# A change to a kernel

A Trainium2 kernel in raw Bass. Each change is traced through the code before it is run; then its result is given, and at the end why.

## The inputs

From the reference program:

~~~python
D_MODEL = 1024
BATCH = 1
SEQ = 256
DEPTH = 2
CHUNK = 64
Q_BLOCK = 128
N_A_LAYERS = DEPTH // 2
N_B_LAYERS = DEPTH - N_A_LAYERS
DIFF_HEADS = 8
DIFF_HEAD_DIM = D_MODEL // (2 * DIFF_HEADS)
DIFF_V_DIM = 2 * DIFF_HEAD_DIM
SB_HEADS = 16
SB_HEAD_DIM = D_MODEL // SB_HEADS
PEER_HEADS = 8
PEER_N_KEYS = 128
PEER_N_EXPERTS = PEER_N_KEYS * PEER_N_KEYS
PEER_TOPK = 16
PEER_QUERY_DIM = 128
PEER_HALF = PEER_QUERY_DIM // 2
PEER_TOKEN_BLOCK = 128
ROPE_THETA = 10000.0
LN_EPS = 1e-5
RMS_EPS = 1e-5
DEEPNORM_ALPHA = (2.0 * DEPTH) ** 0.25
DEEPNORM_BETA = (8.0 * DEPTH) ** -0.25
N_A_LAYERS_2 = DEPTH // 2
N_B_LAYERS_2 = DEPTH - N_A_LAYERS_2
D_FF = 2816
RMS_EPS_2 = 1e-6
RWKV_HEAD = 64
RWKV_HEADS = D_MODEL // RWKV_HEAD
DECAY_LORA = 64
AAA_LORA = 64
GATE_LORA = 128
GN_EPS = 64e-5
ATT_HEAD = 64
Q_HEADS = D_MODEL // ATT_HEAD
KV_HEADS = 4
GROUP = Q_HEADS // KV_HEADS
WINDOW = 128
BLOCK = 128
KV_WIDTH = KV_HEADS * ATT_HEAD
MASK_VALUE = -1e30
def setup_inputs(seed=0):
    out = dict(first_inputs(seed))
    for name, value in second_inputs(seed + 1).items():
        if name != "x":
            out[name + "_2"] = value
    return out
def setup_inputs(seed=0):
    import zlib
    import numpy as np
    out = dict(_drawn_inputs(seed))
    spreads = {}
    factors = {'subln_g_a': 2.849, 'rwkv_w1_2': 8.0, 'rwkv_w2_2': 8.0, 'attn_b_q_2': 7.433}
    for name, (base, spread) in spreads.items():
        noise = np.random.default_rng([zlib.crc32(name.encode()), seed]).standard_normal(out[name].shape)
        drawn = base * np.exp(spread * noise) if base else spread * noise
        out[name] = __import__('jax').numpy.asarray(drawn.astype(out[name].dtype))
    for name, factor in factors.items():
        out[name] = (out[name] * factor).astype(out[name].dtype)
    return out
~~~

## The kernel

This version passes the check below. Parts that the changes do not touch are left out, as marked.

~~~python
from contextlib import ExitStack
import math
import numpy as np
import concourse.bass as bass
from concourse import mybir
from concourse.alu_op_type import AluOpType as ALU
ACT = mybir.ActivationFunctionType
AX = mybir.AxisListType.X
F32 = mybir.dt.float32
R32 = mybir.dt.float32r
U32 = mybir.dt.uint32
P = 128
SEQ, D = 256, 1024
TB = SEQ // P
KT = D // P
# ... lines 16 to 19 left out
HD = 64
DIFF_HEADS, HEADS = 8, 16
# ... lines 22 to 26 left out
LEVELS = 7
# ... lines 28 to 40 left out
for _l in range(2):
    for _s in (1, 3, 5):
        ROWS[f"post{_l}{_s}"] = len(ROWS)
for _s in ("gn_g", "gn_b", "b_o", "pre00", "pre02", "pre04", "pre10", "pre12", "pre14", "kv_g"):
# ... lines 45 to 51 stand in the diff
def constants():
    c = np.zeros((P, N_CN), np.float32)
    def put(name, a):
        o, n = CN[name]
        c[:, o:o + n] = np.asarray(a, np.float32).reshape(P, n)
    pos = np.arange(SEQ, dtype=np.float32)
    inv = (np.float32(10000.0) ** (-np.arange(0, HD, 2, dtype=np.float32) / np.float32(HD))).astype(np.float32)
    ang = pos[:, None] * inv[None, :]
    cos, sin = np.cos(ang), np.sin(ang)
    by_part = lambda a: a.reshape(TB, P, -1).transpose(1, 0, 2)
    put("cos", by_part(np.concatenate([cos, cos], 1)))
    put("sin", by_part(np.concatenate([-sin, sin], 1)))
    t, k = np.arange(SEQ)[:, None], np.arange(SEQ)[None, :]
    put("diff_mask", by_part(np.where(k // 64 <= t // 64, 0.0, -1e30)))
    put("sb_mask", by_part(np.where(k < t, 0.0, -1e30)))
# ... lines 67 to 74 stand in the diff
        ho[:HD, j, 2 * j] = 1
        ho[HD:, j, 2 * j + 1] = 1
    put("head_ones", ho)
    fixed = np.concatenate([np.eye(P), np.broadcast_to(np.arange(P), (P, P)), np.ones((P, 1))], 1).astype(np.float32)
# ... lines 79 to 82 left out
    def tick(self, event):
        self.n += self.step
        self.at[event] = self.n
        return self.sem
# ... lines 87 to 99 left out
def bcast(ap, axis, n):
    a = ap.unsqueeze(axis)
    shape = list(a.shape)
    shape[axis] = n
    return a.broadcast_to(shape)
# ... lines 105 to 110 left out
    for tb in range(TB):
# ... lines 112 to 120 left out
N_HOT, BY_ACT = 4, 3
# ... lines 122 to 126 left out
def piece_list(dram):
    out, begin = [], {}
    cols = lambda a, lo=0, hi=None: [a[i] for i in range(lo, hi if hi is not None else a.shape[0])]
    def rows(a, block=0):
# ... lines 131 to 169 left out
def place(nc, ctx):
    t = Names()
    def sb(c, name, shape, dt=F32):
        return c.enter_context(nc.sbuf_tensor(name, shape, dt))
# ... lines 174 to 176 left out
    t.ident, t.iota, t.ones = t.fixed[:, 0:P], t.fixed[:, P:2 * P], t.fixed[:, 2 * P:]
# ... lines 178 to 183 left out
    t.bank = [ctx.enter_context(nc.psum_tensor(f"bank{i}", [P, HALF], F32)) for i in range(8)]
# ... lines 185 to 216 left out
        d.cos, d.sin, d.mask = sb(c, "cos", [P, 128]), sb(c, "sin", [P, 128]), sb(c, "diff_mask", [P, 512])
# ... lines 218 to 221 left out
        d.qt, d.kt = sb(c, "df_qt", [P, KT, SEQ]), sb(c, "df_kt", [P, KT, SEQ])
# ... lines 223 to 279 left out
    with ExitStack() as ctx1:
        t.rwkv = r = Names()
        full = [P, KT, SEQ]
        with ExitStack() as c:
            r.two_hi, r.two_lo = sb(c, "ri_two_hi", full, R32), sb(c, "ri_two_lo", full, R32)
        r.ar = sb(ctx1, "rw_ar", [P, KT, TB, 2, P])
        r.bt, r.kt = sb(ctx1, "rw_bt", [P, KT, SEQ]), sb(ctx1, "rw_kt", [P, KT, SEQ])
        r.v, r.g = sb(ctx1, "rw_v", [P, TB, D]), sb(ctx1, "rw_g", [P, TB, D])
        r.bonus, r.carry = sb(ctx1, "rw_bonus", [P, TB, HEADS]), sb(ctx1, "rw_carry", [P, KT])
        with ExitStack() as c:
            r.u, r.xm = sb(c, "ri_u", full), [sb(c, f"ri_xm{i}", full) for i in range(2)]
            r.ss = sb(c, "ri_ss", [P, TB, 3])
            r.head_ones = sb(c, "head_ones", [P, 128])
            r.xx, r.r, r.ld = (sb(c, f"ri_{x}", full) for x in ("xx", "r", "ld"))
            r.t, r.dec = sb(c, "ri_t", full), sb(c, "ri_dec", full)
            r.hid = [sb(c, f"ri_hid{i}", [P, SEQ]) for i in range(2)]
            r.g1, r.g2 = sb(c, "ri_g1", [P, KT, P]), sb(c, "ri_g2", [P, D])
            with ExitStack() as c1:
                r.w1, r.a1 = sb(c1, "ri_w1", [P, KT, 64]), sb(c1, "ri_a1", [P, KT, 64])
                r.w2, r.a2 = sb(c1, "ri_w2", [64, D]), sb(c1, "ri_a2", [64, D])
# ... lines 300 to 311 stand in the diff
            t.sum["pre04"] = sum_tiles(c, "pre04", D)
    t.k_sh = sb(ctx, "k_shared", [P, KV_HEADS, SEQ])
    t.v_sh = sb(ctx, "v_shared", [P, TB, KV_HEADS, 2, HD])
# ... lines 315 to 324 left out
        s.mask, s.mask_r = sb(c, "swa_mask", [P, 512]), sb(c, "swa_mask_r", [P, 512], R32)
# ... lines 326 to 337 left out
SIGNALS = {
# ... lines 339 to 374 left out
class Shared:
    def __init__(self, nc, ctx, dram, out):
# ... lines 377 to 385 left out
        made = {n: Signal(ctx.enter_context(nc.semaphore(n))) for n in SIGNALS}
        s.weights_hi, s.weights_lo, s.used = made["weights_hi"], made["weights_lo"], made["used"]
        s.half = made["half"]
# ... lines 389 to 394 left out
        s.state_t, s.state_s, s.state_v = made["state_t"], made["state_s"], made["state_v"]
# ... lines 396 to 412 left out
def keys_before(group):
    return EARLY + group * 7 // 8
STEPS = LEVELS * (HEADS // 4)
# ... lines 416 to 425 stand in the diff
    def __init__(self, shared, e):
        self.k, self.t, self.s, self.e = shared, shared.t, shared.s, e
    def run(self):
# ... lines 429 to 453 left out
    def turn_over(self, n, bank):
        e, ident = self.e, self.t.ident_r
# ... lines 456 to 469 left out
        e, bank = self.e, self.t.bank
# ... lines 471 to 480 left out
    def rows(self, n, banks, xh, xl, first, final):
        for tb in range(TB):
# ... lines 483 to 487 left out
    def last_rows(self, tag, n, banks, parts, ready=None):
        for tb in range(TB):
# ... lines 490 to 495 left out
            if tb == 0:
                last.then_inc(self.s.half.tick(tag), 1)
    def product_out(self, tag, n, banks, xh, xl, first=True):
# ... lines 499 to 507 left out
        for tb in range(TB):
# ... lines 509 to 514 left out
        for tb in range(TB):
# ... lines 516 to 518 left out
        for tb in range(TB):
# ... lines 520 to 535 left out
        for tb in range(TB):
# ... lines 537 to 541 left out
        for bank in banks:
# ... lines 543 to 545 left out
        tb, n, heads = groups[0]
# ... lines 547 to 564 left out
    def diff_scores(self, g):
        e, s, t, d = self.e, self.s, self.t, self.t.diff
        tb, n, heads = DIFF_GROUPS[g]
# ... lines 568 to 570 left out
        banks = [t.bank[4 + 2 * (g % 2) + m] for m in range(2)]
# ... lines 572 to 580 left out
        bank, xh, xl = t.bank, t.xt_hi, t.xt_lo
# ... lines 582 to 619 left out
        for tb in range(TB):
# ... lines 621 to 633 left out
        for tb in range(TB):
# ... lines 635 to 641 left out
        e, s, p, bank = self.e, self.s, self.t.peer[layer], self.t.bank[7]
# ... lines 643 to 648 left out
        bank, xh, xl, tag = t.bank, t.xt_hi, t.xt_lo, ("00", "10")[layer]
# ... lines 650 to 696 left out
    def stick(self):
        e, s, t, k, begin = self.e, self.s, self.t, self.t.stick, self.k.begin
        bank, xh, xl = t.bank, t.xt_hi, t.xt_lo
# ... lines 700 to 711 left out
        for g, step in in_step(len(HEAD_GROUPS), 7):
            tb, n, heads = HEAD_GROUPS[g]
            if step == 0 and g % 2 == 0:
                if g >= 4:
                    e.wait_ge(*s.heads_v(("sk_arg", g - 3)))
                banks = [bank[g % 4], bank[g % 4 + 1]]
# ... lines 718 to 763 left out
        for half in range(2):
# ... lines 765 to 779 left out
    def swa(self):
        e, s, t, w, begin = self.e, self.s, self.t, self.t.swa, self.k.begin
        bank = t.bank
# ... lines 783 to 791 left out
        for g, step in in_step(len(HEAD_GROUPS), 7):
            tb, n, heads = HEAD_GROUPS[g]
            if step == 0 and g % 2 == 0:
                if g >= 4:
                    e.wait_ge(*s.heads_s(("sw_exp", g - 3)))
                banks = [bank[g % 4], bank[g % 4 + 1]]
# ... lines 798 to 819 left out
    def lora_in(self, name, bank, w1, rank, x):
# ... lines 821 to 823 left out
        last.then_inc(self.s.state_t.tick(("lora", name)), 1)
    def lora_out(self, name, n, w2):
# ... lines 826 to 828 left out
        for j in range(KT):
# ... lines 830 to 833 left out
            if j % 2:
                last.then_inc(s.state_t.tick(("lora", name, j)), 1)
    def rwkv(self):
        e, s, t, r, begin = self.e, self.s, self.t, self.t.rwkv, self.k.begin
        bank, xh, xl = t.bank, t.xt_hi, t.xt_lo
# ... lines 839 to 841 left out
        for tb in range(TB):
# ... lines 843 to 870 left out
        for k in range(KT):
            self.rows(n + k, (4, 5, 6, 7), xh[:, k, :], xl[:, k, :], k == 0, k == KT - 1)
            if k == 1:
# ... lines 874 to 878 left out
                last.then_inc(s.state_t.tick(("norms",)), 1)
            elif k == 3:
                e.wait_ge(*s.state_v(("inv_norm",)))
                e.wait_ge(*self.k.loaded("spread"))
                for j in range(KT):
# ... lines 884 to 887 left out
                    last.then_inc(s.state_t.tick(("spread", j)), 1)
# ... lines 889 to 892 left out
            elif k == 5:
                e.wait_ge(*s.state_v(("r_k",)))
                for tb in range(TB):
# ... lines 896 to 898 left out
                    last.then_inc(s.state_t.tick(("bonus", tb)), 1)
            elif k == 6:
                e.wait_ge(*s.state_s(("hid", "g")))
                e.wait_ge(*s.state_s(("bonus", 1)))
                for tb in range(TB):
                    for h in range(2):
                        last = e.matmul(bank[2 * tb + h][:, :], r.hid[0][:, tb * P:(tb + 1) * P],
                                        r.g2[:, h * HALF:(h + 1) * HALF], start=True, stop=True)
                        last.then_inc(s.state_t.tick(("gate", tb, h)), 1)
        self.chunks()
        e.wait_ge(*s.state_s(("y_new", 1, 3)))
# ... lines 910 to 913 left out
    def chunks(self):
        e, s, t, r = self.e, self.s, self.t, self.t.rwkv
        e.wait_ge(*s.state_s(("gate", 1, 1)))
        e.wait_ge(*s.state_v(("inputs",)))
        for tb in range(TB):
            self.grams(tb)
            if tb:
                self.new_state()
            for n in range(STEPS + 3):
                if n >= 3 and n - 3 < STEPS - 4:
                    self.turn_inverse(tb, n - 3)
                if 6 <= n < STEPS + 2:
# ... lines 926 to 1008 stand in the diff
        for w, x in ((0, r.bt), (1, r.kt)):
            for n in range(2):
                bank = t.bank[U_BANKS[2 * w + n]]
                for i in range(4):
                    last = e.transpose(bank[:, i * P:(i + 1) * P], x[:, 4 * n + i, 0:P], t.ident)
                last.then_inc(s.state_t.tick(("nat", w, n)), 1)
    def new_state(self):
# ... lines 1016 to 1022 stand in the diff
            e.matmul(out, nat[:, 0, j, :], uj, start=True, stop=False)
            last = e.matmul(out, nat[:, 1, j, :], r.v[:, 0, j * P:(j + 1) * P], start=False, stop=True)
        last.then_inc(s.state_t.tick(("state",)), 1)
class Scalar:
# ... lines 1027 to 1057 left out
    def pieces_to(self, n):
        e, s = self.e, self.s
        while self.prepared < min(n + 1, len(self.k.pieces)):
# ... lines 1061 to 1065 left out
            e.activation(self.t.hi[m % SPLIT][:, :], self.t.raw[m % RAW][:, :], ACT.Copy).then_inc(
                s.weights_hi.tick(m), 1)
    def turned_hi(self, tag, dst, first_bank=0):
        e, s = self.e, self.s
        for tb in range(TB):
            for n in range(KT // 4):
                wide = self.t.bank[first_bank + 2 * tb + n][:, :].rearrange("p (a t) -> p a t", a=4)
                e.wait_ge(*s.turned((tag, tb, n)))
                e.activation(dst[:, 4 * n:4 * n + 4, tb * P:(tb + 1) * P], wide, ACT.Copy).then_inc(
                    s.turned_hi.tick((tag, tb, n)), 1)
    def turned_copy(self, tag, dst, bank_of, scale, blocks=range(TB)):
        e, s = self.e, self.s
        for tb in blocks:
            for n in range(KT // 4):
                wide = self.t.bank[bank_of(tb, n)][:, :].rearrange("p (a t) -> p a t", a=4)
                e.wait_ge(*s.turned((tag, tb, n)))
                e.activation(dst[:, 4 * n:4 * n + 4, tb * P:(tb + 1) * P], wide, ACT.Copy, scale=scale).then_inc(
# ... lines 1083 to 1091 left out
        for tb in range(TB):
# ... lines 1093 to 1097 left out
    def post_banks(self, tag, n, shared=None):
        e, s = self.e, self.s
        e.preload_act_table_set("sqrt_and_others")
        for tb in range(TB):
            e.wait_ge(*(s.used(self.k.stage_end[tag]) if tb else s.half(tag)))
# ... lines 1103 to 1113 left out
    def norm_row(self, tag, first):
        e, s, t = self.e, self.s, self.t
        for tb in range(TB):
# ... lines 1117 to 1122 left out
        for tb in range(TB):
            self.root((tag, tb), t.rs[:, tb, 2:3])
        e.wait_ge(*s.turned(("row", tag)))
        e.activation(t.rs_row[:, :], t.bank[7][:, 0:SEQ], ACT.Copy).then_inc(s.norm_s.tick(("row", tag)), 1)
# ... lines 1127 to 1129 left out
        for tb in range(TB):
# ... lines 1131 to 1133 left out
    def col(self, n, event, bank, dst, scale=1.0):
# ... lines 1135 to 1146 left out
        tb, n, heads = DIFF_GROUPS[g]
# ... lines 1148 to 1201 left out
        for tb in range(TB):
# ... lines 1203 to 1221 left out
    def copy_gates(self, layer, group):
        e, s, p = self.e, self.s, self.t.peer[layer]
        n_up, t0 = keys_before(group), group * N_HOT
        wide = self.t.bank[group % 4][:, :].rearrange("p (t i) -> p i t", t=N_HOT)
# ... lines 1226 to 1372 left out
    def split(self, name, src, dst):
        e, s = self.e, self.s
        for part in range(2):
            ks = slice(4 * part, 4 * part + 4)
            e.wait_ge(*s.state_v(("part", name, part)))
            e.activation(dst[:, ks, :], src[:, ks, :], ACT.Copy).then_inc(s.state_s.tick(("split", name, part)), 1)
    def lora_hid(self, name, n, bank, rank, f):
        e, s = self.e, self.s
        e.wait_ge(*s.state_t(("lora", name)))
        e.activation(self.t.rwkv.hid[n][0:rank, :], self.t.bank[bank][0:rank, 0:SEQ], f).then_inc(
            s.state_s.tick(("hid", name)), 1)
    def lora_out(self, name, dst, bias):
        e, s = self.e, self.s
        for j in range(KT):
            if j % 2 == 0:
                e.wait_ge(*s.state_t(("lora", name, j + 1)))
            e.activation(dst[:, j, :], self.t.bank[4 + j // 2][:, j % 2 * SEQ:(j % 2 + 1) * SEQ], ACT.Sigmoid,
                         bias=self.k.ch(bias, j)).then_inc(s.state_s.tick(("lora", name, j)), 1)
    def rwkv(self):
# ... lines 1392 to 1395 left out
        for tb in range(TB):
# ... lines 1397 to 1428 left out
        for k in range(KT):
            self.piece(begin["rwkv", "v"] + k)
            if k == 0:
                e.wait_ge(*s.evac(("rw_k", KT - 1)))
                e.wait_ge(*s.state_v(("decays",)))
                e.wait_ge(*s.state_t(("lora", "a", KT - 1)))
# ... lines 1435 to 1439 left out
            elif k == 1:
                e.wait_ge(*s.state_t(("norms",)))
                e.activation(r.inv_norm[:, :], t.bank[0][0:HEADS, 0:SEQ], ACT.Sqrt).then_inc(
# ... lines 1443 to 1445 left out
            elif k == 5:
                for tb in range(TB):
                    e.wait_ge(*s.state_t(("bonus", tb)))
                    e.activation(r.bonus[:, tb, :], t.bank[tb][:, 0:HEADS], ACT.Copy).then_inc(
                        s.state_s.tick(("bonus", tb)), 1)
            elif k == 6:
                e.wait_ge(*s.state_v(("reads",)))
                for tb in range(TB):
                    for h in range(2):
                        e.wait_ge(*s.state_t(("gate", tb, h)))
                        e.activation(r.g[:, tb, h * HALF:(h + 1) * HALF], t.bank[2 * tb + h][:, :],
                                     ACT.Copy).then_inc(s.state_s.tick(("gate", tb, h)), 1)
# ... lines 1458 to 1465 left out
        e.activation(r.z[:, :, :], r.y[:, tb, :].rearrange("p (h i) -> p h i", i=HD), ACT.Square).then_inc(
            s.state_s.tick(("centred", tb)), 1)
    def norm_root(self, tb):
# ... lines 1469 to 1488 stand in the diff
                    self.norm_root(0)
            for name, banks, dst in (("z", Z_BANKS, r.z), ("u", U_BANKS, r.w),
# ... lines 1491 to 1500 stand in the diff
                    for n in range(2):
                        e.wait_ge(*s.state_t(("nat", w, n)))
                        e.activation(nat[:, w, 4 * n:4 * n + 4, :],
                                     t.bank[U_BANKS[2 * w + n]][:, :].rearrange("p (k c) -> p k c", k=4),
                                     ACT.Copy).then_inc(s.state_s.tick(("nat", w, n)), 1)
        self.norm_square(1)
        self.norm_root(1)
class Vector:
# ... lines 1509 to 1540 left out
    def step(self, made):
        made.then_inc(self.s.step_v.tick(None), 1)
# ... lines 1543 to 1555 left out
    def turned_lo(self, tag, hi, lo, first_bank=0):
        e, s = self.e, self.s
        for tb in range(TB):
            for n in range(KT // 4):
                wide = self.t.bank[first_bank + 2 * tb + n][:, :].rearrange("p (a t) -> p a t", a=4)
                h, l = (x[:, 4 * n:4 * n + 4, tb * P:(tb + 1) * P] for x in (hi, lo))
                e.wait_ge(*s.turned_hi((tag, tb, n)))
                e.tensor_tensor(l, wide, h.bitcast(F32), ALU.subtract).then_inc(s.turned_lo.tick((tag, tb, n)), 1)
    def close_first(self, tag, y, tiles, first_bank, turn_bank, turned=None):
        e, s, resid, bank = self.e, self.s, self.t.resid, self.t.bank
        close = tiles.close
        st, mv = close.st, close.mv
        for tb in range(TB):
            e.wait_ge(*(s.used(self.k.stage_end[tag]) if tb else s.half(tag)))
# ... lines 1570 to 1579 left out
            e.tensor_scalar(rstd, rstd, LN_EPS, None, ALU.add).then_inc(s.norm_v.tick(("var", tag, tb)), 1)
# ... lines 1581 to 1585 left out
            e.tensor_scalar(tiles.diag[:, tb, :], self.t.ident, rstd, None, ALU.mult).then_inc(
                s.norm_v.tick(("z", turned or tag, tb)), 1)
        self.turned_lo(turned or tag, self.t.xt_hi, self.t.xt_lo, turn_bank)
    def close_tokens(self, tag, y, tiles, first, turned=None):
        e, s, close = self.e, self.s, tiles.close
        for tb in range(TB):
# ... lines 1592 to 1596 left out
            e.scalar_tensor_tensor(self.t.resid[:, tb, :], y[:, tb, :], rstd, close.b[:, :], ALU.mult,
                                   ALU.add).then_inc(s.norm_v.tick(("r", turned, tb) if turned else ("x", tag, tb)), 1)
        if turned:
            self.norm_diag(turned)
    def inv_rms(self, tag, ss, factor, tb, plain=False):
# ... lines 1602 to 1610 left out
        for tb in range(TB):
# ... lines 1612 to 1614 left out
        for tb in range(TB):
# ... lines 1616 to 1620 left out
        for tb in range(TB):
# ... lines 1622 to 1628 left out
        for tb in range(TB):
# ... lines 1630 to 1635 left out
        for tb in range(TB):
# ... lines 1637 to 1665 left out
        for tb in range(TB):
# ... lines 1667 to 1670 left out
        for tb in range(TB):
# ... lines 1672 to 1676 left out
        for tb in range(TB):
# ... lines 1678 to 1683 left out
        for tb in range(TB):
# ... lines 1685 to 1696 left out
        for tb in range(TB):
# ... lines 1698 to 1764 left out
        tb, n, heads = DIFF_GROUPS[g]
# ... lines 1766 to 1774 left out
    def diff_squares(self, g):
        e, s, d = self.e, self.s, self.t.diff
        tb, n, heads = DIFF_GROUPS[g]
        c, sq, first = len(heads), d.sq[g % 2], tb * DIFF_HEADS + heads[0]
        mine = d.o[:, tb, heads[0] * P:(heads[0] + c) * P]
# ... lines 1780 to 1828 left out
        for tb in range(TB):
# ... lines 1830 to 1857 left out
    def multiply_gates(self, layer, group):
        e, s, p = self.e, self.s, self.t.peer[layer]
        n_up, t0 = keys_before(group), group * N_HOT
        wide = self.t.bank[group % 4][:, :].rearrange("p (t i) -> p i t", t=N_HOT)
# ... lines 1862 to 1864 left out
        for lo, hi, part in ((0, EARLY, p.early), (EARLY, n_up, p.late)):
            if hi > lo:
                mine = part[:, 0:hi - lo, t0:t0 + N_HOT]
# ... lines 1868 to 1873 left out
        last = e.tensor_tensor(row[:, 0:t0], row[:, 0:t0], g[:, 0:t0], ALU.mult)
# ... lines 1875 to 1944 left out
        for tb in range(TB):
# ... lines 1946 to 1989 left out
        for tb in range(TB):
# ... lines 1991 to 2000 left out
        for half in range(2):
# ... lines 2002 to 2005 left out
        for tb in range(TB):
# ... lines 2007 to 2011 left out
    def swa(self):
# ... lines 2013 to 2025 left out
        for g, step in in_step(len(HEAD_GROUPS), 7):
            tb, n, heads = HEAD_GROUPS[g]
            c, st, sg = len(heads), w.st[g % 3], w.s[g % 3]
            mine = slice(heads[0], heads[-1] + 1, 2)
            neg_max, total, sink, inv = (st[:, i, 0:c] for i in range(4))
# ... lines 2031 to 2062 left out
    def rwkv(self):
# ... lines 2064 to 2079 left out
        for j in range(KT):
# ... lines 2081 to 2084 left out
            elif j == 2:
                e.wait_ge(*s.state_t(("lora", "w")))
                self.mix(2, 1, "k")
            elif j == 5:
                self.split("k", r.xm[1], r.two_hi, r.two_lo)
                e.wait_ge(*s.state_t(("lora", "a")))
# ... lines 2091 to 2114 left out
        for k in range(KT):
# ... lines 2116 to 2127 left out
            elif k == 2:
# ... lines 2129 to 2131 left out
                e.wait_ge(*s.state_t(("norms",)))
# ... lines 2133 to 2136 left out
            elif k == 3:
                for j in range(KT):
                    e.wait_ge(*s.state_t(("spread", j)))
# ... lines 2140 to 2148 left out
            elif k == 6:
                e.wait_ge(*s.state_v(("r_k",)))
                e.tensor_tensor(r.bt[:, :, :], r.bt[:, :, :], r.dec[:, :, :], ALU.mult)
                e.tensor_tensor(r.kt[:, :, :], r.kt[:, :, :], r.dec[:, :, :], ALU.mult).then_inc(
# ... lines 2153 to 2164 left out
    def group_norm(self, tb, vb):
# ... lines 2166 to 2168 left out
        for q in (2, 3):
            e.wait_ge(*s.state_s(("y_new", tb, q)))
        e.wait_ge(*s.state_v(("y_new", tb, 1)))
        self.step(e.tensor_reduce(mean, yh, AX, ALU.add))
        self.step(e.tensor_scalar(mean, mean, 1.0 / HD, None, ALU.mult))
        e.tensor_tensor(yh, yh, bcast(mean, 2, HD), ALU.subtract).then_inc(s.state_v.tick(("centred", tb)), 1)
# ... lines 2175 to 2177 left out
        self.step(e.tensor_reduce(var, r.z[:, :, :], AX, ALU.add))
        e.tensor_scalar(var, var, 1.0 / HD, GN_EPS, ALU.mult, ALU.add).then_inc(s.state_v.tick(("var", tb)), 1)
# ... lines 2180 to 2182 left out
        self.step(e.tensor_tensor(yh, yh, bcast(var, 2, HD), ALU.mult))
        yield
        self.step(e.tensor_tensor(y, y, vb, ALU.add))
        yield
        e.tensor_tensor(y, y, r.g[:, tb, :], ALU.mult).then_inc(s.state_v.tick(("y", tb)), 1)
    def off_part(self, tb, n):
# ... lines 2189 to 2216 stand in the diff
            m = n - 2
# ... lines 2218 to 2228 stand in the diff
            pass
    def new_state(self):
        e, s, t, r = self.e, self.s, self.t, self.t.rwkv
        e.wait_ge(*s.state_t(("state",)))
        for n in range(2):
            for half in range(2):
                rr = slice(half * HD, (half + 1) * HD)
                src = t.bank[2 + n][:, :].rearrange("p (k c) -> p k c", k=4)[rr, :, half * HD:(half + 1) * HD]
                last = e.tensor_tensor(r.state[rr, 4 * n:4 * n + 4, half * HD:(half + 1) * HD], src,
                                       bcast(r.carry[rr, 4 * n:4 * n + 4], 2, HD), ALU.mult)
        last.then_inc(s.state_v.tick(("state",)), 1)
        self.bonus_values(0, r.v[:, 0, :])
    def chunks(self):
        e, s, t, r = self.e, self.s, self.t, self.t.rwkv
# ... lines 2243 to 2262 stand in the diff
class Sync:
    def __init__(self, shared, e):
        self.k, self.t, self.s, self.e = shared, shared.t, shared.s, e
    def run(self):
        e, s = self.e, self.s
        for n, (src) in enumerate(self.k.pieces):
# ... lines 2269 to 2272 left out
class Pool:
# ... lines 2274 to 2280 left out
    def const(self, group, name, out, rows=P):
# ... lines 2282 to 2334 left out
    def rwkv(self):
# ... lines 2336 to 2347 left out
        e.wait_ge(*s.state_t(("lora", "a", KT - 1)))
# ... lines 2349 to 2387 left out
def lay_out(i):
# ... lines 2389 to 2398 left out
    rows = [a["ln_g"][l, s] if w == 0 else a["ln_b"][l, s] for l in range(2) for s in range(2) for w in range(2)]
# ... lines 2400 to 2438 left out
~~~

## The check

Each version is built for the chip and then run in the instruction-level simulator with its race detector on. The run must end, and the outputs must be finite and agree with the reference within bounds. A version can fail by a data race, a semaphore race, a deadlock, NaN or inf, wrong values, a read of memory that it has not written, or a refusal by the build. The simulator fills memory that was never written with NaN and refuses most reads of bytes that still belong to an earlier tile.

## Change 1, to the kernel above

~~~diff
--- before.py
+++ after.py
@@ -45,7 +45,7 @@
     ROWS[_s] = len(ROWS)
 CN = {}
 for _name, _n in (("cos", 128), ("sin", 128), ("diff_mask", 512), ("sb_mask", 512),
-                  ("swa_mask", 512), ("gram_mask", 256), ("levels", 128 * LEVELS),
+                  ("swa_mask", 512), ("gram_mask", 256), ("levels", HD * LEVELS),
                   ("head_ones", 128), ("spread", D)):
     CN[_name] = (sum(v[1] for v in CN.values()), _n)
 N_CN = sum(v[1] for v in CN.values())
@@ -67,8 +67,9 @@
     put("swa_mask", by_part(np.where((k <= t) & (t - k < 128), 0.0, -1e30)))
     s, t = np.arange(P)[:, None], np.arange(P)[None, :]
     put("gram_mask", np.concatenate([s < t, s <= t], 1))
+    s, t = np.arange(P)[:, None] % HD, np.arange(HD)[None, :]
     put("levels", np.stack([(s // (2 << l) == t // (2 << l)) & ((s >> l) % 2 == 0) & ((t >> l) % 2 == 1)
-                            for l in range(LEVELS)], 1))
+                            for l in range(LEVELS - 1)] + [s == t], 1))
     put("spread", np.arange(P)[:, None] == np.arange(D)[None, :] // HD)
     ho = np.zeros((P, KT, HEADS))
     for j in range(KT):
@@ -300,12 +301,13 @@
             r.kk = sb(c, "ri_kk", full)
             r.inv_norm, r.spread = sb(c, "ri_inv_norm", [HEADS, SEQ]), sb(c, "ri_spread", [HEADS, D])
         with ExitStack() as c:
-            r.gram_mask, r.levels = sb(c, "gram_mask", [P, 256]), sb(c, "levels", [P, 128 * LEVELS])
+            r.gram_mask, r.levels = sb(c, "gram_mask", [P, 256]), sb(c, "levels", [P, HD * LEVELS])
             r.gn_g, r.gn_b = sb(c, "gn_g", [P, D]), sb(c, "gn_b", [P, D])
             r.gn_st, r.y = sb(c, "gn_st", [P, 2, HEADS]), sb(c, "rw_y", [P, TB, D])
             r.gram = sb(c, "rc_gram", [P, HEADS, 2, 2, P])
-            r.inv, r.inv_t = sb(c, "rc_inv", [P, HEADS, P]), sb(c, "rc_inv_t", [P, HEADS, P])
-            r.off, r.wt = sb(c, "rc_off", [P, HEADS, P]), sb(c, "rc_wt", [P, HEADS, P])
+            r.own, r.off = sb(c, "rc_own", [P, HEADS, HD]), sb(c, "rc_off", [P, HEADS, HD])
+            r.inv, r.inv_t = sb(c, "rc_inv", [P, HEADS, HD]), sb(c, "rc_inv_t", [P, HEADS, HD])
+            r.wt, r.full_t = sb(c, "rc_wt", [P, HEADS, HD]), sb(c, "rc_full_t", [P, HEADS, P])
             r.z, r.w = sb(c, "rc_z", [P, HEADS, HD]), sb(c, "rc_u", [P, HEADS, HD])
             r.state = sb(c, "rc_state", [P, KT, P])
         with ExitStack() as c:
@@ -416,10 +418,13 @@
 TURN, FIRST, SECOND = (0, 1), (2, 3, 4), (5, 6, 7)
 Z_BANKS, U_BANKS = (0, 1, 2, 3), (4, 5, 6, 7)
 SIDE_STEPS = (8, 12, 16, 20, 24)
+LAST = STEPS - HEADS // 4
+MASK_STEPS = (6, 10, 14, 18)
+HALVES = (slice(0, HD), slice(HD, P))
 def half(h):
     return slice(h % 2 * HD, (h % 2 + 1) * HD)
-def own_head(bank, half):
-    return bank[:, :].rearrange("p (a x) -> p a x", a=2)[:, :, half * (P + HD):half * (P + HD) + HD]
+def four_heads(bank):
+    return bank[:, 0:4 * HD].rearrange("p (h i) -> p h i", h=4)
 def keys_by_token(t):
     return t.rwkv.ar[:, :, 0, :, :].rearrange("p k w c -> p w k c")
 class Tensor:
@@ -926,83 +931,124 @@
                     self.second_product(tb, n - 2)
                 if 4 <= n < STEPS:
                     self.first_product(tb, n)
+                if n in (STEPS - 1, STEPS):
+                    self.values_given(tb, n - STEPS + 1)
             self.values(tb)
             if tb == 0:
                 self.turn_keys()
     def grams(self, tb):
         e, s, t, r = self.e, self.s, self.t, self.t.rwkv
         ts = slice(tb * P, (tb + 1) * P)
-        for h in range(HEADS):
-            rr, j, b = slice((h % 2) * HD, (h % 2 + 1) * HD), h // 2, h % 8
-            rhs = r.ar[rr, j, tb, :, :].rearrange("p a t -> p (a t)")
-            if h >= 8:
-                e.wait_ge(*s.state_v(("gram", tb, h - 8)))
-            elif tb == 0 and h == 4:
+        for q in range(HEADS // 4):
+            if q >= 2:
+                e.wait_ge(*s.state_v(("gram", tb, q - 2)))
+                e.wait_ge(*s.state_s(("gram", tb, q - 2)))
+            elif tb and q == 0:
+                e.wait_ge(*s.state_v(("y_new", 0, 1)))
+                e.wait_ge(*s.state_s(("y_new", 0, 3)))
+            elif tb:
+                e.wait_ge(*s.state_s(("nat", 1, 1)))
+            elif q:
                 e.wait_ge(*s.evac(("rw_v", 1)))
-            elif tb and h < 4:
-                e.wait_ge(*(s.state_v if h < 2 else s.state_s)(("y_new", 0, h)))
-            elif tb:
-                e.wait_ge(*s.state_s(("nat", (h - 4) // 2, h % 2)))
-            e.matmul(t.bank[b][:, 0:SEQ], r.bt[rr, j, ts], rhs, start=True, stop=True)
-            last = e.matmul(t.bank[b][:, SEQ:], r.kt[rr, j, ts], rhs, start=True, stop=True)
-            last.then_inc(s.state_t.tick(("gram", tb, h)), 1)
+            for w, x in ((0, r.bt), (1, r.kt)):
+                for i in range(2):
+                    for o in range(2):
+                        rr, j = HALVES[o], 2 * q + i
+                        last = e.matmul(t.bank[4 * (q % 2) + 2 * w + o][:, i * SEQ:(i + 1) * SEQ], x[rr, j, ts],
+                                        r.ar[rr, j, tb, :, :].rearrange("p a t -> p (a t)"), start=True, stop=True)
+                last.then_inc(s.state_t.tick(("gram", tb, q, w)), 1)
     def first_product(self, tb, n):
         e, s, t, r = self.e, self.s, self.t, self.t.rwkv
         bank, q = t.bank[FIRST[n % 3]], n % 4
-        e.wait_ge(*s.state_v(("off", tb, n)))
         e.wait_ge(*s.state_s(("inv", tb, n - 4)))
         if n >= 7:
             e.wait_ge(*s.state_s(("wt", tb, n - 3)))
-        elif tb:
-            e.wait_ge(*s.state_v(("state",)))
-        for i in range(4):
-            last = e.matmul(bank[:, i * P:(i + 1) * P], r.off[:, 4 * q + i, :], r.inv[:, 4 * q + i, :], start=True,
-                            stop=True)
+        else:
+            e.wait_ge(*s.state_v(("gram", tb, 3)))
+            e.wait_ge(*s.state_s(("gram", tb, 2)))
+            if tb:
+                e.wait_ge(*s.state_v(("state",)))
+        if n >= LAST:
+            a, b = HALVES
+            for i in range(4):
+                last = e.matmul(bank[b, i * HD:(i + 1) * HD], r.gram[a, 4 * q + i, 0, 0, b], r.inv[a, 4 * q + i, :],
+                                start=True, stop=True)
+        else:
+            e.wait_ge(*s.state_v(("off", tb, n)))
+            for i in range(4):
+                for hf in HALVES:
+                    last = e.matmul(bank[hf, i * HD:(i + 1) * HD], r.off[hf, 4 * q + i, :], r.inv[hf, 4 * q + i, :],
+                                    start=True, stop=True)
         last.then_inc(s.state_t.tick(("first", tb, n)), 1)
     def second_product(self, tb, n):
         e, s, t, r = self.e, self.s, self.t, self.t.rwkv
         bank, q = t.bank[SECOND[n % 3]], n % 4
         e.wait_ge(*s.state_s(("wt", tb, n)))
-        e.wait_ge(*s.state_v(("inv_t", tb, n - 3 if n >= 7 else n - 4)))
+        if n >= 7:
+            e.wait_ge(*s.state_v(("inv_t", tb, n - 3)))
+        else:
+            e.wait_ge(*s.state_v(("inv_t", tb, n - 4)))
+            e.wait_ge(*s.state_s(("gram", tb, 3)))
         for i in range(4):
-            last = e.matmul(bank[:, i * P:(i + 1) * P], r.wt[:, 4 * q + i, :], r.inv_t[:, 4 * q + i, :], start=True,
-                            stop=True)
+            if n >= LAST:
+                a, b = HALVES
+                last = e.matmul(bank[a, i * HD:(i + 1) * HD], r.wt[b, 4 * q + i, :], r.inv_t[b, 4 * q + i, :],
+                                start=True, stop=True)
+            else:
+                for hf in HALVES:
+                    last = e.matmul(bank[hf, i * HD:(i + 1) * HD], r.wt[hf, 4 * q + i, :], r.inv_t[hf, 4 * q + i, :],
+                                    start=True, stop=True)
         last.then_inc(s.state_t.tick(("second", tb, n)), 1)
     def turn_inverse(self, tb, n):
         e, s, t, r = self.e, self.s, self.t, self.t.rwkv
         bank, q = t.bank[TURN[n % 2]], n % 4
         e.wait_ge(*s.state_v(("inv_t", tb, n)))
-        e.wait_ge(*(s.state_s(("inv", tb, n - 2)) if n >= 2 else s.state_v(("gram", tb, 8 + n))))
+        e.wait_ge(*(s.state_s(("inv", tb, n - 2)) if n >= 2 else s.state_v(("gram", tb, 2))))
         for i in range(4):
-            last = e.transpose(bank[:, i * P:(i + 1) * P], r.inv_t[:, 4 * q + i, :], t.ident)
+            for hf in HALVES[0:1 if n >= LAST - 4 else 2]:
+                last = e.matmul(bank[hf, i * HD:(i + 1) * HD], r.inv_t[hf, 4 * q + i, :], t.ident[hf, hf], start=True,
+                                stop=True)
         last.then_inc(s.state_t.tick(("turned", tb, n)), 1)
+    def values_given(self, tb, q):
+        e, s, t, r, bank = self.e, self.s, self.t, self.t.rwkv, self.t.bank[Z_BANKS[q]]
+        e.wait_ge(*s.state_v(("masked", tb, q)))
+        if q >= 2:
+            e.wait_ge(*s.state_s(("wt", tb, STEPS - 1)))
+        if tb:
+            self.by_state(bank, q, 0)
+        for i in range(4):
+            h = 4 * q + i
+            last = e.matmul(bank[:, i * HD:(i + 1) * HD], r.gram[:, h, 1, 0, :], r.v[:, tb, h * HD:(h + 1) * HD],
+                            start=not tb and i == 0, stop=i == 3)
+        last.then_inc(s.state_t.tick(("z", tb, q)), 1)
+    def by_state(self, bank, q, w):
+        r = self.t.rwkv
+        for i in range(2):
+            self.e.matmul(bank[:, i * P:(i + 1) * P], r.ar[:, 2 * q + i, 1, w, :], r.state[:, 2 * q + i, :],
+                          start=i == 0, stop=False)
     def values(self, tb):
         e, s, t, r = self.e, self.s, self.t, self.t.rwkv
-        pair = lambda x, h: x[:, 2 * (h // 2):2 * (h // 2) + 2, :].rearrange("p h i -> p (h i)")
-        vh = lambda h: r.v[:, tb, (h // 2) * P:(h // 2 + 1) * P]
-        by_state = lambda w, h: [(r.ar[:, h // 2, tb, w, :], r.state[:, h // 2, :])] if tb else []
-        def product(bank, i, terms):
-            for n, (lhs, rhs) in enumerate(terms):
-                last = e.matmul(bank[:, i * P:(i + 1) * P], lhs, rhs, start=n == 0, stop=n == len(terms) - 1)
-            return last
-        for q in range(HEADS // 4):
-            for i in range(4):
-                h = 4 * q + i
-                last = product(t.bank[Z_BANKS[q]], i, [(r.gram[:, h, 1, 0, :], vh(h))] + by_state(0, h))
-            last.then_inc(s.state_t.tick(("z", tb, q)), 1)
+        for q in (2, 3):
+            self.values_given(tb, q)
         e.wait_ge(*s.state_v(("inv_t", tb, STEPS - 1)))
+        e.wait_ge(*s.state_s(("full", tb)))
         for q in range(HEADS // 4):
             e.wait_ge(*(s.state_v if q < 2 else s.state_s)(("z_new", tb, q)))
             for i in range(4):
                 h = 4 * q + i
-                last = product(t.bank[U_BANKS[q]], i, [(r.inv_t[:, h, :], pair(r.z, h))])
+                last = e.matmul(t.bank[U_BANKS[q]][:, i * HD:(i + 1) * HD], r.full_t[:, h, :], r.z[:, h, :], start=True,
+                                stop=True)
             last.then_inc(s.state_t.tick(("u", tb, q)), 1)
         for q in range(HEADS // 4):
+            bank = t.bank[Z_BANKS[q]]
             e.wait_ge(*(s.state_v if q < 2 else s.state_s)(("u_new", tb, q)))
+            if tb:
+                self.by_state(bank, q, 1)
             for i in range(4):
-                h = 4 * q + i
-                last = product(t.bank[Z_BANKS[q]], i, [(r.gram[:, h, 1, 1, :], vh(h)),
-                                                       (r.gram[:, h, 0, 1, :], pair(r.w, h))] + by_state(1, h))
+                h, out = 4 * q + i, bank[:, i * HD:(i + 1) * HD]
+                e.matmul(out, r.gram[:, h, 1, 1, :], r.v[:, tb, h * HD:(h + 1) * HD], start=not tb and i == 0,
+                         stop=False)
+                last = e.matmul(out, r.gram[:, h, 0, 1, :], r.w[:, h, :], start=False, stop=i == 3)
             last.then_inc(s.state_t.tick(("y", tb, q)), 1)
     def turn_keys(self):
         e, s, t, r = self.e, self.s, self.t, self.t.rwkv
@@ -1016,7 +1062,7 @@
         e, s, t, r = self.e, self.s, self.t, self.t.rwkv
         nat = keys_by_token(t)
         e.wait_ge(*s.state_s(("nat", 1, 1)))
-        e.wait_ge(*s.state_v(("gram", 1, 11)))
+        e.wait_ge(*s.state_s(("gram", 1, 2)))
         for j in range(KT):
             out = t.bank[2 + j // 4][:, (j % 4) * P:(j % 4 + 1) * P]
             uj = r.w[:, 2 * j:2 * j + 2, :].rearrange("p h i -> p (h i)")
@@ -1469,20 +1515,39 @@
         e, s, var = self.e, self.s, self.t.rwkv.gn_st[:, 1, :]
         e.wait_ge(*s.state_v(("var", tb)))
         e.activation(var, var, ACT.Sqrt).then_inc(s.state_s.tick(("root", tb)), 1)
+    def grams(self, tb, q):
+        e, s, t, r, base = self.e, self.s, self.t, self.t.rwkv, 4 * q
+        e.wait_ge(*s.state_t(("gram", tb, q, 1)))
+        for o in range(2):
+            last = e.activation(r.gram[:, base + o:base + 4:2, 1, :, :].rearrange("p h a t -> p h (a t)"),
+                                t.bank[4 * (q % 2) + 2 + o][:, :].rearrange("p (h x) -> p h x", h=2), ACT.Copy)
+        last.then_inc(s.state_s.tick(("gram", tb, q)), 1)
+        e.wait_ge(*s.state_v(("gram", tb, q)))
+        for hf in HALVES:
+            last = e.activation(r.own[hf, base:base + 4, :], r.gram[hf, base:base + 4, 0, 0, hf], ACT.Copy)
+        last.then_inc(s.state_s.tick(("own", tb, q)), 1)
     def chunks(self):
         e, s, t, r = self.e, self.s, self.t, self.t.rwkv
-        wide = lambda b: t.bank[b][:, :].rearrange("p (h t) -> p h t", h=4)
-        for tb in range(TB):
+        for tb in range(TB):
+            for q in range(HEADS // 4):
+                self.grams(tb, q)
             for n in range(STEPS + 3):
                 m = n - 3
                 if 0 <= m < STEPS - 4:
                     e.wait_ge(*s.state_t(("turned", tb, m)))
-                    e.activation(r.inv[:, 4 * (m % 4):4 * (m % 4) + 4, :], wide(TURN[m % 2]), ACT.Copy).then_inc(
-                        s.state_s.tick(("inv", tb, m)), 1)
+                    rows = HALVES[0] if m >= LAST - 4 else slice(0, P)
+                    e.activation(r.inv[rows, 4 * (m % 4):4 * (m % 4) + 4, :], four_heads(t.bank[TURN[m % 2]])[rows, :, :],
+                                 ACT.Copy).then_inc(s.state_s.tick(("inv", tb, m)), 1)
                 if 4 <= n < STEPS:
                     e.wait_ge(*s.state_t(("first", tb, n)))
-                    e.activation(r.wt[:, 4 * (n % 4):4 * (n % 4) + 4, :], wide(FIRST[n % 3]), ACT.Copy).then_inc(
-                        s.state_s.tick(("wt", tb, n)), 1)
+                    rows = HALVES[1] if n >= LAST else slice(0, P)
+                    e.activation(r.wt[rows, 4 * (n % 4):4 * (n % 4) + 4, :], four_heads(t.bank[FIRST[n % 3]])[rows, :, :],
+                                 ACT.Copy).then_inc(s.state_s.tick(("wt", tb, n)), 1)
+                if n == STEPS:
+                    e.wait_ge(*s.state_v(("inv_t", tb, LAST - 1)))
+                    for hf in HALVES:
+                        last = e.activation(r.full_t[hf, :, hf], r.inv_t[hf, :, :], ACT.Copy)
+                    last.then_inc(s.state_s.tick(("full", tb)), 1)
                 if tb and n == SIDE_STEPS[0] + 1:
                     self.norm_square(0)
                 elif tb and n == SIDE_STEPS[1] + 1:
@@ -1491,10 +1556,8 @@
                                      ("y", Z_BANKS, r.y[:, tb, :].rearrange("p (h i) -> p h i", i=HD))):
                 for q in (2, 3):
                     e.wait_ge(*s.state_t((name, tb, q)))
-                    for half in range(2):
-                        last = e.activation(dst[:, 4 * q + half:4 * q + 4:2, :], own_head(t.bank[banks[q]], half),
-                                            ACT.Copy)
-                    last.then_inc(s.state_s.tick((name + "_new", tb, q)), 1)
+                    e.activation(dst[:, 4 * q:4 * q + 4, :], four_heads(t.bank[banks[q]]), ACT.Copy).then_inc(
+                        s.state_s.tick((name + "_new", tb, q)), 1)
             if tb == 0:
                 nat = keys_by_token(t)
                 for w in range(2):
@@ -2189,28 +2252,42 @@
         e, s, r = self.e, self.s, self.t.rwkv
         level, q = divmod(n, 4)
         hs = slice(4 * q, 4 * q + 4)
-        mask = bcast(r.levels[:, level * P:(level + 1) * P], 1, 4)
-        e.wait_ge(*s.state_v(("gram", tb, 4 * q + 3)))
+        mask = bcast(r.levels[:, level * HD:(level + 1) * HD], 1, 4)
+        e.wait_ge(*s.state_s(("own", tb, q)))
         if level == 1:
             e.wait_ge(*s.state_v(("inv_t", tb, q)))
         elif level:
             e.wait_ge(*s.state_t(("first", tb, n - 4)))
-        e.tensor_tensor(r.off[:, hs, :], r.gram[:, hs, 0, 0, :], mask, ALU.mult).then_inc(
-            s.state_v.tick(("off", tb, n)), 1)
+        e.tensor_tensor(r.off[:, hs, :], r.own[:, hs, :], mask, ALU.mult).then_inc(s.state_v.tick(("off", tb, n)), 1)
+    def gram(self, tb, q):
+        e, s, r = self.e, self.s, self.t.rwkv
+        mask = bcast(r.gram_mask[:, :], 1, 2)
+        e.wait_ge(*s.state_t(("gram", tb, q, 0)))
+        for o in range(2):
+            last = e.tensor_tensor(r.gram[:, 4 * q + o:4 * q + 4:2, 0, :, :].rearrange("p h a t -> p h (a t)"),
+                                   self.t.bank[4 * (q % 2) + o][:, :].rearrange("p (h x) -> p h x", h=2), mask, ALU.mult)
+        last.then_inc(s.state_v.tick(("gram", tb, q)), 1)
+    def first_level(self, tb, q):
+        e, s, r, hs = self.e, self.s, self.t.rwkv, slice(4 * q, 4 * q + 4)
+        ident = bcast(r.levels[:, (LEVELS - 1) * HD:LEVELS * HD], 1, 4)
+        self.off_part(tb, q)
+        e.wait_ge(*s.state_v(("off", tb, q)))
+        e.tensor_tensor(r.inv_t[:, hs, :], r.off[:, hs, :], ident, ALU.add).then_inc(
+            s.state_v.tick(("inv_t", tb, q)), 1)
+    def mask_second(self, tb, q):
+        e, s, r = self.e, self.s, self.t.rwkv
+        mine = r.gram[:, 4 * q:4 * q + 4, 1, :, :].rearrange("p h a t -> p h (a t)")
+        e.wait_ge(*s.state_s(("gram", tb, q)))
+        e.tensor_tensor(mine, mine, bcast(r.gram_mask[:, :], 1, 4), ALU.mult).then_inc(
+            s.state_v.tick(("masked", tb, q)), 1)
     def chunk(self, tb, side):
         e, s, t, r = self.e, self.s, self.t, self.t.rwkv
-        mask, ident = bcast(r.gram_mask[:, :], 1, 2), bcast(t.ident, 1, 4)
-        for h in range(HEADS):
-            e.wait_ge(*s.state_t(("gram", tb, h)))
-            e.tensor_tensor(r.gram[:, h, :, :, :].rearrange("p w a t -> p w (a t)"),
-                            t.bank[h % 8][:, :].rearrange("p (w x) -> p w x", w=2), mask, ALU.mult).then_inc(
-                                s.state_v.tick(("gram", tb, h)), 1)
-            if h % 4 == 3:
-                n, hs = h // 4, slice(h - 3, h + 1)
-                self.off_part(tb, n)
-                e.wait_ge(*s.state_v(("off", tb, n)))
-                e.tensor_tensor(r.inv_t[:, hs, :], r.off[:, hs, :], ident, ALU.add).then_inc(
-                    s.state_v.tick(("inv_t", tb, n)), 1)
+        quads = HEADS // 4
+        for q in range(quads + 1):
+            if q < quads:
+                self.gram(tb, q)
+            if q:
+                self.first_level(tb, q - 1)
         if tb:
             self.new_state()
         for n in range(3, STEPS + 2):
@@ -2218,11 +2295,17 @@
             if m >= 4:
                 hs = slice(4 * (m % 4), 4 * (m % 4) + 4)
                 e.wait_ge(*s.state_t(("second", tb, m)))
-                e.tensor_tensor(r.inv_t[:, hs, :], r.inv_t[:, hs, :],
-                                t.bank[SECOND[m % 3]][:, :].rearrange("p (h t) -> p h t", h=4), ALU.add).then_inc(
-                                    s.state_v.tick(("inv_t", tb, m)), 1)
-            if n + 1 < STEPS:
+                product = four_heads(t.bank[SECOND[m % 3]])
+                if m >= LAST:
+                    a, b = HALVES
+                    made = e.tensor_copy(r.full_t[a, hs, b], product[a, :, :])
+                else:
+                    made = e.tensor_tensor(r.inv_t[:, hs, :], r.inv_t[:, hs, :], product, ALU.add)
+                made.then_inc(s.state_v.tick(("inv_t", tb, m)), 1)
+            if n + 1 < LAST:
                 self.off_part(tb, n + 1)
+            if n in MASK_STEPS:
+                self.mask_second(tb, MASK_STEPS.index(n))
             if n in SIDE_STEPS:
                 next(side, None)
         for _ in side:
@@ -2243,20 +2326,21 @@
         e.wait_ge(*self.k.loaded("chunk"))
         e.wait_ge(*self.k.loaded("gn"))
         e.wait_ge(*s.state_s(("gate", 1, 1)))
+        e.wait_ge(*s.state_v(("inputs",)))
+        e.memset(r.full_t[HALVES[1], :, HALVES[0]], 0.0)
         self.step(e.memset(r.state[:, :, :], 0.0))
         side = iter(())
         for tb in range(TB):
             self.chunk(tb, side)
-            vb = r.wt[:, 0:KT, :].rearrange("p h t -> p (h t)") if tb else r.v[:, 0, :]
+            vb = r.wt[:, :, :].rearrange("p h i -> p (h i)") if tb else r.v[:, 0, :]
             if tb:
                 self.bonus_values(tb, vb)
             for name, banks, dst in (("z", Z_BANKS, r.z), ("u", U_BANKS, r.w),
                                      ("y", Z_BANKS, r.y[:, tb, :].rearrange("p (h i) -> p h i", i=HD))):
                 for q in (0, 1):
                     e.wait_ge(*s.state_t((name, tb, q)))
-                    for half in range(2):
-                        last = e.tensor_copy(dst[:, 4 * q + half:4 * q + 4:2, :], own_head(t.bank[banks[q]], half))
-                    last.then_inc(s.state_v.tick((name + "_new", tb, q)), 1)
+                    e.tensor_copy(dst[:, 4 * q:4 * q + 4, :], four_heads(t.bank[banks[q]])).then_inc(
+                        s.state_v.tick((name + "_new", tb, q)), 1)
             side = self.group_norm(tb, vb)
         for _ in side:
             pass
~~~

### Trace

1. The hunks in order.
 - `levels` shrinks from 128 to HD columns per level. Slots 0..5 hold masks modulo 64, slot 6 holds `s == t`.
 - SBUF: `own`, `off`, `inv`, `inv_t`, `wt` are [P,16,64]; `full_t` is [P,16,128].
 - Names `LAST`, `MASK_STEPS`, `HALVES`, `four_heads` appear and `own_head` goes.
 - Tensor: `grams` by quads over banks 0-3 or 4-7, products by 64-halves, `values_given`, `by_state`, a new `values`, a changed wait in `new_state`.
 - Scalar: `grams` writes gram slot 1 and `own`; half-row copies; `full_t` diagonal; simpler z/u/y copies.
 - Vector: `gram`, `first_level`, `mask_second`, last level into `full_t`, a memset, and `vb` over `r.wt`.

2. Constants and sizes. STEPS = 7*4 = 28, LAST = 24. The stack is (128,7,64), which reshapes to (128,448) = HD*LEVELS. The old four big buffers took 4*2048 = 8192 words; the new six take 5*1024+2048 = 7168. Space falls.

3. Is the algebra kept? Levels 0..5 stay inside 64-blocks. `own[hf]` = `gram[hf, ..., 0, 0, hf]`, and the products pair `hf` rows with `hf` outputs. Level 6 first: lhsT `gram[a, h, 0, 0, b]`, rhs `inv[a]`, giving off^T·inv_a on rows b. Second: lhsT `wt[b]`, rhs `inv_t[b]`, giving inv_a^T·off·inv_t_b on rows a, stored at `full_t[a, hs, b]`. The diagonal comes from `inv_t`, the lower-left from the memset. That is the full block inverse, and every quarter of `full_t` has a writer.

4. Gram layout. Tensor writes head half o, i = 0,1, into bank `4*(q%2)+2*w+o`, column i*256, with j=2q+i, so head 4q+2i+o. Vector reads bank +o into `4*q+o:4*q+4:2`, slot 0; Scalar reads bank +2+o into slot 1. Heads agree. The two row tiles go to different banks.

5. Bank reuse in `grams`. tb=0 q=0 takes banks 0-3, freed by `("gate", 1, 1)` in `chunks`; q=1 takes 4-7 after `evac(("rw_v", 1))`. q=2,3 wait for both engines' `gram` of q-2: Vector's is banks +0,+1, Scalar's +2,+3. tb=1 q=0 waits for `y_new` (0,1) on Vector and (0,3) on Scalar, the last readers of 0-3. q=1 waits for `nat` (1,1), the last reader of 4-7. `new_state` on banks 2,3 waits for Scalar gram (1,2), their reader.

6. First trips of the products. turn 0,1 on banks 0,1 wait for Vector gram 2: their last reader. first(4),(5),(6) use banks 3,4,2; the waits are Scalar gram 2 (banks 2,3), Vector gram 3 (bank 4), and `state` when tb=1. second(4),(5),(6) use 6,7,5; Scalar gram 3 covers 6,7, and bank 5 is covered by Vector gram 3, already awaited at first(4).

7. A middle trip, n=12. turn(9) awaits inv_t(9) and inv(7). second(10), bank 6, awaits wt(10) and inv_t(7), the reader of second(7) in bank 6. first(12), bank 2, awaits inv(8), off(12), wt(9), the reader of bank 2. Reuse of `off`: off(16) waits for first(12). Slot wt(12) is rewritten after first(12) completes, behind second(8); PSUM writes land in issue order on TensorE.

8. Last trips. turn(20..23) makes only half a; Scalar reads only `HALVES[0]`, and first(24..27) reads only `inv[a]`. first(24..27) writes rows b, and Scalar reads rows b. No unwritten PSUM rows are read.
 `values_given` q=0 runs at n=27 after first(27), which awaited inv(23). Banks 0 and 1 (turns 22 and 23) are therefore drained. q=2,3 wait for wt(27); banks 2 and 3 were first(27) and first(25). U banks 4-7: bank 4 was first(26), covered by wt(27); 5-7 by `inv_t` 27.

9. Does dropping `start` for later heads break sums? As the Trainium skill's PSUM page says, a first_mm clears bits over the whole 2 KiB bank for the written quadrants, and later matmuls overwrite where clear. tb=0: head 0 starts, heads 1-3 land on clear bits. tb=1: `by_state` i=0 starts, i=1 overwrites columns 128:256, then the gram terms add. State is block diagonal, so column pairs match heads. In y the same pattern holds: v term first, then w term, per 64 columns. No second start interrupts an open group.

10. Half products: row tiles 0 and 64 both write one bank, on partitions 0-63 and 64-127. The PSUM page warns of different row tiles in one bank; its measured collision between row tiles is for one bank × quadrant, and these are different quadrants. The quoted AWS guide is stricter. In the level-6 steps only one row tile writes the bank. This stays the residual doubt rather than a fault the measured rule names.

11. SBUF hazards. `own` at tb=1 is rewritten after Vector gram(1,q), later in Vector order than the tb=0 readers. `inv_t` at tb=1 is rewritten after `own`(1,q), later in Scalar order than the `full_t` copy. `full_t` at tb=0 is read by u, before any tb=1 product. Slot 1: Scalar writes, Vector masks after state_s gram, Tensor reads after `masked`. The y term uses slot 1 as masked too, and slot 0 from `gram`.
 `inv_t` read by the diagonal copy waits for inv_t(23); later steps write only `full_t`.

12. The memset of `full_t` lands on bytes of the previous scope (`g2`, `kk`). It waits for `gate`(1,1) and `inputs`. Scalar's first write of `r.gram` follows Tensor's grams, which followed the same two events. The end of Pool's work there is left out, so it cannot be confirmed in print; Vector's `inputs` closes the printed part. The memset has no increment of its own, but Vector is strict FIFO and its later increments, which u awaits, follow.

13. Cycles? Vector gram(2) needs Tensor q=2, needing gram 0 from both. Scalar's own(q) needs Vector gram(q); Vector's first_level(q-1) comes after gram(q), and Scalar has what it needs by then. mask_second at n=6 needs gram(0) from Scalar, long done. Scalar at n=28 needs inv_t(23), made at Vector n=25. `values` needs `full`, with no return edge. Nothing closes a loop.

14. `vb` for tb=1: `r.wt` flattened is 16*64 = 1024 = D. Vector has awaited second(27), the last reader. `r.z` as norm scratch: the side generator is emptied before z_new, and Scalar has already passed `var`(0).

15. Weighing: every new access traced is ordered and every value has a writer. The riskiest is `values_given` into banks 0 and 1 inside the loop, closed by `e.wait_ge(*s.state_s(("inv", tb, n - 4)))` in first(27). The remaining doubts are two row tiles in one bank and the unseen Pool lines. The forecast is a pass.

Verdict before the run: it passes the check (chance of passing: 83 in 100).

### Result

The version passed the check. It also gave the right result on a Trainium2 chip.

## Why change 1 passed

A near version failed with a data race:

~~~text
RaceCondition: Single-core race (core 0)
WRITE(rc_full_t) without proper synchronization with prior op READ(ri_kk) which is DVE instruction #3035, but this WRITE is only synchronized with DVE instructions through #3033.
Prior Instruction I-35525 : DVE TensorScalarPtr out=[dt.float32@rw_ar_set:[[4096, 128], [512, 8], [1, 128]]] in=[dt.float32@ri_kk_set:[[2048, 128], [256, 8], [1, 128]], -1, dt.float32@ri_ld_set:[[2048, 128], [256, 8], [1, 128]]] op0=AluOpType.mult reverse0=False op1=AluOpType.mult reverse1=False apply_transpose=False is_tensor_scalar_addr=False is_scalar_tensor_tensor=True is_tensor_tensor_scan=False negate_second_output=False 
[cut]
~~~

From that version to this one:

~~~diff
--- before.py
+++ after.py
@@ -2327,4 +2327,5 @@
         e.wait_ge(*self.k.loaded("gn"))
         e.wait_ge(*s.state_s(("gate", 1, 1)))
+        e.wait_ge(*s.state_v(("inputs",)))
         e.memset(r.full_t[HALVES[1], :, HALVES[0]], 0.0)
         self.step(e.memset(r.state[:, :, :], 0.0))
~~~

The easiest place to break is the new memset in Vector `chunks`: `e.memset(r.full_t[HALVES[1], :, HALVES[0]], 0.0)`. `rc_full_t` stands in a scope opened after the one holding `ri_kk` closed, and the message shows that they share bytes. In the old `chunks`, Vector's first printed write to a buffer of that scope was the memset of `r.state`.

`e.wait_ge(*s.state_v(("inputs",)))`, directly before the memset, keeps it right. The near version differs by that one line. Its run reports WRITE(rc_full_t) against the READ of ri_kk in DVE instruction #3035, with the write synchronized only through #3033. The reader is a Vector instruction that writes `rw_ar`. The printed part of the message does not name the writing instruction. In the printed code the first write of `full_t` is this memset, also on Vector, and the one added wait stands directly before it. `("gate", 1, 1)`, a Scalar event, did not carry knowledge of #3035.

The deciding rule comes from the message: the checker does not take issue order on Vector as ordering an overwrite after an earlier read, so Vector needs a wait that covers that read, or an explicit drain. The Trainium skill's VectorE page measures stale same-engine read-after-write, not this write-after-read; the near version on a chip is not run.

Elsewhere, `("inv", tb, n - 4)` guards the PSUM banks taken early by `values_given`. This version also gave the right result on a chip.

The trace in hindsight. The forecast was right. Step 12 decided it: it put the memset on bytes of the previous scope, named `kk`, and closed it with `inputs`. Step 15 ranked `values_given` as riskiest instead, though the near run broke at `full_t`. 

Step 12 rested on left-out lines: where `inputs` is ticked, and Pool's work in that scope. The simulator's pass settles the Pool doubt for the checker. The row-tile doubt of step 10 is settled in the simulator by its pass; on the chip, one right result is consistent with the different-quadrant measurement but does not prove the stricter AWS wording wrong.

To carry over. When a change adds a first write to a buffer placed over a closed scope, find the last reader and the last writer of those bytes on every engine, the new writer's own included, and check that a semaphore wait or, on its own engine, an explicit drain covers them before the write.
